# A change to a kernel

A Trainium2 kernel in Tile. Each change is traced through the code before it is run; then its result is given, and at the end why.

## The inputs

From the reference program:

~~~python
D_MODEL = 1024
BATCH = 1
SEQ = 256
DEPTH = 1
POOL_WIDTH = D_MODEL // 2
POOL_WINDOWS = (2, 4, 8, 16)
N_POOL_GROUPS = len(POOL_WINDOWS)
POOL_GROUP = POOL_WIDTH // N_POOL_GROUPS
N_HEADS = 8
HEAD_DIM = 64
ATTN_WIDTH = N_HEADS * HEAD_DIM
MOBA_BLOCK = 256
MOBA_TOPK = 3
Q_CHUNK = 32
D_FF = 4 * D_MODEL
N_BRANCHES = 2
IN_WIDTH = POOL_WIDTH + 3 * ATTN_WIDTH + N_BRANCHES * D_MODEL
EPS = 1e-6
NEG = -1e30
kernel_name = "hybrid_pool_moba_gated_block"
_drawn_inputs = setup_inputs
def setup_inputs(seed: int = 0) -> dict:
    key = jax.random.key(seed)
    ks = jax.random.split(key, 16)
    f32 = jnp.float32
    def nrm(k, shape, fan_in):
        return jax.random.normal(k, shape, f32) * (fan_in ** -0.5)
    def gain(k, shape):
        return 1.0 + 0.02 * jax.random.normal(k, shape, f32)
    L = DEPTH
    return {
        "x": jax.random.normal(ks[0], (BATCH, SEQ, D_MODEL), f32),
        "norm_mix_pre": gain(ks[1], (L, D_MODEL)),
        "w_in": nrm(ks[2], (L, D_MODEL, IN_WIDTH), D_MODEL),
        "b_gate": 0.01 * jax.random.normal(ks[3], (L, N_BRANCHES * D_MODEL), f32),
        "pool_w": nrm(ks[4], (L, N_POOL_GROUPS, POOL_GROUP, POOL_GROUP), POOL_GROUP),
        "pool_scale": gain(ks[5], (L, POOL_WIDTH)),
        "w_branch_pool": nrm(ks[6], (L, POOL_WIDTH, D_MODEL), POOL_WIDTH),
        "w_branch_attn": nrm(ks[7], (L, ATTN_WIDTH, D_MODEL), ATTN_WIDTH),
        "w_out": nrm(ks[8], (L, D_MODEL, D_MODEL), D_MODEL),
        "norm_mix_post": gain(ks[9], (L, D_MODEL)),
        "norm_mlp_pre": gain(ks[10], (L, D_MODEL)),
        "w_up": nrm(ks[11], (L, D_MODEL, D_FF), D_MODEL),
        "w_down": nrm(ks[12], (L, D_FF, D_MODEL), D_FF),
        "norm_mlp_post": gain(ks[13], (L, D_MODEL)),
    }
def setup_inputs(seed=0):
    import zlib
    import numpy as np
    out = dict(_drawn_inputs(seed))
    spreads = {}
    factors = {'norm_mix_pre': 3.095,
     'b_gate': 23.742,
     'pool_scale': 10.784,
     'norm_mix_post': 10.387,
     'norm_mlp_pre': 44.023,
     'norm_mlp_post': 54.194}
    for name, (base, spread) in spreads.items():
        noise = np.random.default_rng([zlib.crc32(name.encode()), seed]).standard_normal(out[name].shape)
        drawn = base * np.exp(spread * noise) if base else spread * noise
        out[name] = __import__('jax').numpy.asarray(drawn.astype(out[name].dtype))
    for name, factor in factors.items():
        out[name] = (out[name] * factor).astype(out[name].dtype)
    return out
~~~

## The kernel

This version passes the check below.

~~~python
from contextlib import ExitStack
import concourse.bass as bass
import concourse.tile as tile
from concourse import mybir
from concourse.masks import make_identity
from concourse._compat import with_exitstack
F32 = mybir.dt.float32
F32R = mybir.dt.float32r
BF16 = mybir.dt.bfloat16
AF = mybir.ActivationFunctionType
ALU = mybir.AluOpType
AX = mybir.AxisListType
ENG = mybir.EngineType
P = 128
D = 1024
S = 256
NT = S // P
KD = D // P
H = 8
DH = 64
PW = 512
AW = 512
NG = 4
DFF = 4096
EPS = 1e-6
QSCALE = DH ** -0.5
MASKED = -1e33
@with_exitstack
def hybrid_block(ctx: ExitStack, tc: tile.TileContext, x, norm_mix_pre, w_in, b_gate, pool_w, pool_scale,
                 w_branch_pool, w_branch_attn, w_out, norm_mix_post, norm_mlp_pre, w_up, w_down,
                 norm_mlp_post, out):
    nc = tc.nc
    ctx.enter_context(tc.manual_schedule(engines={ENG.PE, ENG.Activation, ENG.DVE, ENG.SP, ENG.Pool}))
    const = ctx.enter_context(tc.tile_pool(name="const", bufs=1))
    act = ctx.enter_context(tc.tile_pool(name="act", bufs=1))
    wraw = ctx.enter_context(tc.tile_pool(name="wraw", bufs=3))
    wspl = ctx.enter_context(tc.tile_pool(name="wspl", bufs=4))
    junk = ctx.enter_context(tc.tile_pool(name="junk", bufs=1))
    small = ctx.enter_context(tc.tile_pool(name="small", bufs=2))
    psum = ctx.enter_context(tc.tile_pool(name="psum", bufs=8, space=bass.MemoryType.PSUM))
    def bank(name):
        return psum.tile([P, 512], F32, tag="bank", name=name)
    mix = ExitStack()
    mixer = mix.enter_context(tc.tile_pool(name="mixer", bufs=1))
    fill = nc.const_aps.tensor(1.0, [P, P], BF16)
    busy = bank("busy")
    def keep_busy(n):
        for _ in range(n):
            nc.tensor.matmul(busy[:, 0:P], fill, fill, start=True, stop=True)
    keep_busy(26)
    eps = const.tile([P, 1], F32, name="eps")
    nc.vector.memset(eps, EPS)
    warm = const.tile([P, 1], F32, name="warm")
    nc.scalar.activation(warm, eps, AF.Sqrt)
    ident = const.tile([P, P], F32, name="ident")
    make_identity(nc, ident)
    class Block:
        def __init__(self, w, k0, nk, c0, n, name, by=None):
            self.w, self.k0, self.nk, self.c0, self.n, self.name, self.by = w, k0, nk, c0, n, name, by or nk
        def load(self, k=0):
            if k == 0:
                self.raw = wraw.tile([P, self.nk, self.n], F32, tag="raw", name=self.name + "_r")
            r0 = (self.k0 + k) * P
            nc.sync.dma_start(self.raw[:, k:k + self.by, :], self.w[
                r0:r0 + self.by * P, self.c0:self.c0 + self.n].rearrange("(k p) c -> p k c", p=P))
        def allot(self):
            self.hi = wspl.tile([P, self.nk, self.n], F32R, tag="hi", name=self.name + "_h")
            self.lo = wspl.tile([P, self.nk, self.n], F32R, tag="lo", name=self.name + "_l")
        def split_hi(self, k=0, eng=None):
            s = slice(k, k + self.by)
            if eng:
                eng.tensor_copy(self.hi[:, s, :], self.raw[:, s, :])
            else:
                nc.scalar.activation(self.hi[:, s, :], self.raw[:, s, :], AF.Copy)
        def split_lo(self, eng, k=0, c=slice(None)):
            s = slice(k, k + self.by)
            eng.tensor_tensor(self.lo[:, s, c], self.raw[:, s, c], self.hi[:, s, c].bitcast(F32), ALU.subtract)
        def split(self, shared):
            self.allot()
            for k in range(0, self.nk, self.by):
                self.split_piece(k, shared)
        def split_piece(self, k, shared, hi=None):
            cut = self.n * 11 // 16
            self.split_hi(k, hi)
            if shared:
                self.split_lo(nc.vector, k, slice(0, cut))
                self.split_lo(nc.gpsimd, k, slice(cut, self.n))
            else:
                self.split_lo(nc.vector, k)
        def load_all(self):
            for k in range(0, self.nk, self.by):
                self.load(k)
    NCH = DFF // 512
    order = []
    def group(w, c0, n, rows, name, by=None):
        nk = 2048 // n
        g = [Block(w, k0, nk, c0, n, f"{name}_{k0}", by) for k0 in range(rows.start, rows.stop, nk)]
        order.extend(g)
        return g
    all_k = range(0, KD)
    bv = [Block(w_in[0], k0, 4, PW + 2 * AW, 512, f"v_{k0}", by=1) for k0 in (0, 4)]
    bq = group(w_in[0], PW, 512, all_k, "q", by=2)
    bk = group(w_in[0], PW + AW, 512, all_k, "k")
    bp = group(w_in[0], 0, 512, all_k, "p")
    bg = [group(w_in[0], PW + 3 * AW + 512 * i, 512, all_k, f"g{i}") for i in range(4)]
    bb = [group(w[0], c * 512, 512, range(0, 4), f"b{n}{c}")
          for c in range(2) for n, w in (("p", w_branch_pool), ("a", w_branch_attn))]
    bo = group(w_out[0], 0, D, all_k, "o")
    bu, bd = [None] * NCH, [None] * NCH
    for j in (0, 1):
        bu[j] = group(w_up[0], j * 512, 512, all_k, f"up{j}")
    for j in range(NCH):
        bd[j] = group(w_down[0], 0, D, range(4 * j, 4 * j + 4), f"dn{j}")
        if j + 2 < NCH:
            bu[j + 2] = group(w_up[0], (j + 2) * 512, 512, all_k, f"up{j + 2}")
    done = [0, 0]
    shared = [b for g in bb + [bq, bo, bu[0], bu[1]] for b in g]
    def load_next():
        if done[0] < len(order):
            order[done[0]].load_all()
            done[0] += 1
    def next_block():
        done[1] += 1
        return order[done[1] - 1]
    def split_next(n=1):
        for _ in range(n):
            if done[1] < len(order):
                b = next_block()
                b.split(b in shared)
                load_next()
    x_sb = act.tile([P, NT, D], F32, name="x_sb")
    def load_x(t, n):
        c = slice(n * 512, (n + 1) * 512)
        nc.sync.dma_start(x_sb[:, t, c], x[0, t * P:(t + 1) * P, c])
    class Columns:
        def __init__(self, name, parts, tag):
            self.name, self.parts = name, parts
            self.n = sum(n for _, n in parts)
            self.row = mixer.tile([self.n, P], F32, tag=tag, name=name + "_row")
            self.col = const.tile([P, self.n], F32, name=name + "_col")
        def load(self):
            at = 0
            for src, n in self.parts:
                nc.sync.dma_start(self.row[at:at + n, :], src[0].rearrange("(k p) -> k p", p=P))
                at += n
        def turn(self):
            ps = bank(self.name + "_ps")
            nc.tensor.transpose(ps[:, 0:self.n], self.row, ident[0:self.n, 0:self.n])
            nc.vector.tensor_copy(self.col, ps[:, 0:self.n])
        def __getitem__(self, k):
            return self.col[:, k:k + 1]
    g_mix = Columns("g_mix", [(norm_mix_pre, KD)], "oTh")
    others = Columns("others", [(norm_mlp_pre, KD), (pool_scale, NG), (b_gate, 16)], "oTl")
    G_MLP, P_SCALE, B_GATE = 0, KD, KD + NG
    load_x(0, 0)
    load_x(0, 1)
    g_mix.load()
    crossed = [0, 4, 1, 5, 2, 6, 3, 7]
    for k in crossed:
        bv[k // 4].load(k % 4)
    load_x(1, 0)
    load_x(1, 1)
    load_next()
    others.load()
    dist = const.tile([P, 384], F32, name="dist")
    nc.gpsimd.iota(dist[:, 0:256], pattern=[[1, 256]], base=-P, channel_multiplier=-1,
                   allow_small_or_imprecise_dtypes=True)
    nc.gpsimd.iota(dist[:, 256:384], pattern=[[1, P]], base=0, channel_multiplier=-1,
                   allow_small_or_imprecise_dtypes=True)
    nc.gpsimd.affine_select(out=dist[:, 0:256], in_=dist[:, 0:256], compare_op=ALU.is_ge, fill=MASKED,
                            base=P, pattern=[[-1, 256]], channel_multiplier=1)
    nc.gpsimd.affine_select(out=dist[:, 256:384], in_=dist[:, 256:384], compare_op=ALU.is_ge, fill=MASKED,
                            base=0, pattern=[[-1, P]], channel_multiplier=1)
    def mm3(ps, whl, rhl, start, stop):
        (wh, wl), (rh, rl) = whl, rhl
        nc.tensor.matmul(ps, wh, rh, start=start, stop=False, skip_group_check=True)
        nc.tensor.matmul(ps, wh, rl, start=False, stop=False, skip_group_check=True)
        nc.tensor.matmul(ps, wl, rh, start=False, stop=stop, skip_group_check=True)
    def mm3_wide(pss, xhl, whl, start, stop):
        (xh, xl), (wh, wl) = xhl, whl
        for n, ps in enumerate(pss):
            c = slice(n * 512, (n + 1) * 512)
            nc.tensor.matmul(ps, xh, wh[:, c], start=start, stop=False, skip_group_check=True)
            nc.tensor.matmul(ps, xh, wl[:, c], start=False, stop=False, skip_group_check=True)
        for n, ps in enumerate(pss):
            c = slice(n * 512, (n + 1) * 512)
            nc.tensor.matmul(ps, xl, wh[:, c], start=False, stop=stop, skip_group_check=True)
    def tokens(hl, k, t):
        c = slice(t * P, (t + 1) * P)
        return hl[0][:, k, c], hl[1][:, k, c]
    def wide(blocks, k):
        b = blocks[k // 2]
        return b.hi[:, k % 2, :], b.lo[:, k % 2, :]
    def narrow(blocks, k, c=slice(0, 512)):
        b = blocks[k // 4]
        return b.hi[:, k % 4, c], b.lo[:, k % 4, c]
    def two(ps):
        return ps.rearrange("p (n s) -> p n s", n=2)
    def halves():
        return [(n, slice(n * 512, (n + 1) * 512)) for n in range(2)]
    def sumsq_act(src, ss, scale=1.0):
        o = junk.tile([P, 512], BF16, name="scr_a")[:, 0:src.shape[1]]
        nc.scalar.activation(o, src, AF.Square, scale=scale, accum_out=ss)
    def sumsq_dve(src, ss):
        o = junk.tile([P, 512], BF16, name="scr_v")[:, 0:src.shape[1]]
        nc.vector.scalar_tensor_tensor(o, src, 1.0, src, op0=ALU.mult, op1=ALU.mult, accum_out=ss)
    def sumsq(src, ss):
        sumsq_act(src[:, 0:512], ss[:, 0:1])
        sumsq_act(src[:, 512:768], ss[:, 1:2])
        sumsq_dve(src[:, 768:D], ss[:, 2:3])
    def rstd(ss, rr):
        m = small.tile([P, 1], F32, name="m")
        nc.vector.tensor_scalar(m, ss[:, 0:1], ss[:, 1:2], ss[:, 2:3], op0=ALU.add, op1=ALU.add)
        yield
        sq = small.tile([P, 1], F32, name="sq")
        nc.scalar.activation(sq, m, AF.Sqrt, bias=eps, scale=1.0 / D)
        v = small.tile([P, 1], F32, name="v")
        nc.vector.tensor_scalar(v, m, -0.5 / D, -0.5 * EPS, op0=ALU.mult, op1=ALU.add)
        yield
        r = small.tile([P, 1], F32, name="r")
        nc.vector.reciprocal(r, sq)
        a = small.tile([P, 1], F32, name="nwt")
        nc.vector.scalar_tensor_tensor(a, r, r, v, op0=ALU.mult, op1=ALU.mult)
        nc.vector.scalar_tensor_tensor(rr, a, 1.5, r, op0=ALU.add, op1=ALU.mult)
        yield
    def run(chain):
        for _ in chain:
            pass
    def turn(src, k4, name):
        ps = bank(name)
        for j in range(4):
            nc.tensor.transpose(ps[:, j * P:(j + 1) * P], src[:, (4 * k4 + j) * P:(4 * k4 + j + 1) * P], ident)
        return ps
    def scaled_parts(hl, k, t, ps, gain):
        c = slice(t * P, (t + 1) * P)
        v = ps[:, (k % 4) * P:(k % 4 + 1) * P]
        hi, lo = hl[0][:, k, c], hl[1][:, k, c]
        nc.scalar.activation(hi, v, AF.Copy, scale=gain)
        nc.vector.scalar_tensor_tensor(lo, v, gain, hi.bitcast(F32), op0=ALU.mult, op1=ALU.subtract)
    def turned_parts(hl, t, ps, g):
        for k in crossed:
            scaled_parts(hl, k, t, ps[k // 4], g(k))
    def parts(hi, lo, v):
        nc.scalar.activation(hi, v, AF.Copy)
        nc.vector.tensor_tensor(lo, v, hi.bitcast(F32), ALU.subtract)
    v_sb = mixer.tile([P, NT, AW], F32, name="v_sb")
    xs = act.tile([P, NT, D], F32, tag="xs", name="xs")
    u = tuple(act.tile([P, KD, S], F32R, tag=f"uT_{i}", name=f"u{i}") for i in "hl")
    v_sb = mixer.tile([P, NT, AW], F32, name="v_sb")
    u = tuple(act.tile([P, KD, S], F32R, tag=f"uT_{i}", name=f"u{i}") for i in "hl")
    rr = [const.tile([P, 1], F32, name=f"rr{t}") for t in range(NT)]
    def norm_x(t):
        ss = small.tile([P, 3], F32, name="ss")
        sumsq(x_sb[:, t, :], ss)
        yield
        yield from rstd(ss, rr[t])
    def turn_x(t):
        return [turn(x_sb[:, t, :], k4, f"x_ps{t}{k4}") for k4 in range(2)]
    def u_parts(k, t, ps):
        scaled_parts(u, k, t, ps[k // 4], g_mix[k])
    vps = [bank(f"v_ps{t}") for t in range(NT)]
    def v_rows(t, k, first, last):
        mm3(vps[t], tokens(u, k, t), narrow(bv, k), first, last)
    V, G = nc.vector, nc.gpsimd
    for b in bv:
        b.allot()
    xT = [turn(x_sb[:, 0, :], 0, "x_ps00")]
    g_mix.turn()
    xT.append(turn(x_sb[:, 0, :], 1, "x_ps01"))
    keep_busy(14)
    x1T = []
    for i, k in enumerate(crossed):
        u_parts(k, 0, xT)
        bv[k // 4].split_piece(k % 4, True)
        if i == 4:
            load_next()
        if i == KD - 1:
            x1T.append(turn(x_sb[:, 1, :], 0, "x_ps10"))
        v_rows(0, k, i == 0, i == KD - 1)
    load_next()
    x1T.append(turn(x_sb[:, 1, :], 1, "x_ps11"))
    for i, k in enumerate(crossed):
        u_parts(k, 1, x1T)
        v_rows(1, k, i == 0, i == KD - 1)
        if i == 3:
            for b in bq:
                b.allot()
            bq[0].split_piece(0, True)
    done[1] += 2
    bq[0].split_piece(2, True, nc.vector)
    bq[1].split_piece(0, True)
    bq[1].split_piece(2, True, nc.vector)
    load_next()
    load_next()
    others.turn()
    pw = const.tile([P, NG, P], F32, name="pw")
    nc.sync.dma_start(pw, pool_w[0].rearrange("g c d -> c g d"))
    spread = mixer.tile([P, S], F32, tag="pt0", name="spread")
    rrow = const.tile([P, S], F32, name="rrow")
    def norms_x():
        chains = [norm_x(t) for t in range(NT)]
        for c in chains:
            next(c)
        bk[0].allot()
        bk[0].split_hi()
        for _ in range(3):
            for c in chains:
                next(c)
        for t in range(NT):
            nc.vector.tensor_scalar(spread[:, t * P:(t + 1) * P], ident, 0.0, rr[t], op0=ALU.mult, op1=ALU.add)
        bk[0].split_lo(nc.vector)
        done[1] += 1
        load_next()
    def evac_v():
        for t in range(NT):
            nc.scalar.activation(v_sb[:, t, :], vps[t], AF.Copy, scale=rr[t])
    def turn_factors():
        rps = bank("rr_ps")
        for t in range(NT):
            nc.tensor.transpose(rps[:, t * P:(t + 1) * P], spread[:, t * P:(t + 1) * P], ident)
        nc.vector.tensor_copy(rrow, rps[:, 0:S])
    def by_token(dst, ps):
        nc.vector.tensor_tensor(dst, two(ps), rrow[:, None, :].to_broadcast([P, 2, S]), ALU.mult)
    prob = mixer.tile([P, H, 384], F32, tag="prob", name="prob")
    def fill_slopes(heads, eng):
        for h in heads:
            eng.tensor_scalar(prob[:, h, :], dist, 2.0 ** (-8.0 * (h + 1) / H), None, op0=ALU.mult)
    def features(blocks, f2, evac, name, ahead=2):
        ps = bank(f"{name}_ps{f2}")
        for j in range(2):
            c = slice((2 * f2 + j) * P, (2 * f2 + j + 1) * P)
            for k in range(KD):
                mm3(ps[:, j * S:(j + 1) * S], narrow(blocks, k, c), (u[0][:, k, :], u[1][:, k, :]), k == 0, k == KD - 1)
        if f2 == 0:
            split_next(ahead)
        evac(2 * f2, ps)
    stacked = mixer.tile([P, 2 * H, S], F32R, tag="sg", name="stacked")
    q2, k2 = stacked[:, 0:H, :], stacked[:, H:2 * H, :]
    ql = mixer.tile([P, 4, S], F32R, tag="q_yh", name="ql")
    own = [slice(i * DH, (i + 1) * DH) for i in range(2)]
    def evac_q(f, ps):
        v = two(ps)
        for i in range(2):
            hs = slice(2 * f + i, 2 * f + i + 3, 2)
            r, other = own[i], own[1 - i]
            nc.scalar.activation(q2[r, hs, :], v[r], AF.Copy, scale=QSCALE)
            nc.gpsimd.dma_start(q2[other, hs, :], q2[r, hs, :])
            nc.vector.scalar_tensor_tensor(ql[r, f:f + 2, :], v[r], QSCALE, q2[r, hs, :].bitcast(F32),
                                           op0=ALU.mult, op1=ALU.subtract)
    def evac_k(f, ps):
        v = mixer.tile([P, 2, S], F32, tag=f"pt{1 + f // 2}", name=f"k{f}")
        by_token(v, ps)
        for i in range(2):
            hs = slice(2 * f + i, 2 * f + i + 3, 2)
            r, other = own[i], own[1 - i]
            nc.scalar.activation(k2[r, hs, :], v[r], AF.Copy)
            nc.vector.tensor_tensor(k2[other, hs, :], v[r], k2[r, hs, :].bitcast(F32), ALU.subtract)
    norms_x()
    fill_slopes(range(4), nc.gpsimd)
    features(bq, 0, evac_q, "q", 1)
    evac_v()
    features(bq, 1, evac_q, "q")
    turn_factors()
    fill_slopes(range(4, H), nc.gpsimd)
    features(bk, 0, evac_k, "k")
    features(bk, 1, evac_k, "k")
    nmax = mixer.tile([P, H, 2], F32, name="nmax")
    ssum = mixer.tile([P, 2, H], F32, name="ssum")
    rsum = mixer.tile([P, 2, H], F32, name="rsum")
    spans = ((1, 0, 256), (0, 256, 384))
    def scores(hp):
        pss = [bank(f"s_ps{2 * hp + i}") for i in range(2)]
        for i in range(2):
            h, r = 2 * hp + i, own[i]
            for t in (1, 0):
                c, o = slice(t * P, (t + 1) * P), pss[i][:, (1 - t) * S:(2 - t) * S]
                nc.tensor.matmul(o, q2[:, h, c], k2[:, h, :], start=True, stop=False, skip_group_check=True)
                nc.tensor.matmul(o, ql[r, hp, c], k2[r, h, :], start=False, stop=True, skip_group_check=True)
        for i in range(2):
            h = 2 * hp + i
            for t, a, b in spans:
                nc.vector.scalar_tensor_tensor(prob[:, h, a:b], pss[i][:, a:b], rr[t], prob[:, h, a:b],
                                               op0=ALU.mult, op1=ALU.add)
        hs = slice(2 * hp, 2 * hp + 2)
        for t, a, b in spans:
            nc.vector.tensor_reduce(nmax[:, hs, t], prob[:, hs, a:b], axis=AX.X, op=ALU.max, negate=True)
        for h in range(2 * hp, 2 * hp + 2):
            for t, a, b in spans:
                nc.scalar.activation(prob[:, h, a:b], prob[:, h, a:b], AF.Exp, bias=nmax[:, h, t:t + 1],
                                     accum_out=ssum[:, t, h:h + 1])
    pTs = {}
    def turn_probs(hp):
        for h in range(2 * hp, 2 * hp + 2):
            pp = bank(f"t_ps{h}")
            nc.tensor.transpose(pp[:, 0:P], prob[:, h, 256:384], ident)
            nc.tensor.transpose(pp[:, P:2 * P], prob[:, h, 0:P], ident)
            nc.tensor.transpose(pp[:, 2 * P:3 * P], prob[:, h, P:2 * P], ident)
            pTs[h] = mixer.tile([P, 384], F32, tag="pT", name=f"pT{h}", bufs=4)
            nc.scalar.activation(pTs[h], pp[:, 0:384], AF.Copy)
    def attend(po, hp):
        for h in range(2 * hp, 2 * hp + 2):
            c = slice(h * DH, (h + 1) * DH)
            nc.tensor.matmul(po[0][:, c], pTs[h][:, 0:P], v_sb[:, 0, c], start=True, stop=True, skip_group_check=True)
            nc.tensor.matmul(po[1][:, c], pTs[h][:, P:2 * P], v_sb[:, 0, c], start=True, stop=False,
                             skip_group_check=True)
            nc.tensor.matmul(po[1][:, c], pTs[h][:, 2 * P:3 * P], v_sb[:, 1, c], start=False, stop=True,
                             skip_group_check=True)
    o_sb = mixer.tile([P, NT, AW], F32, name="o_sb")
    oT = tuple(mixer.tile([P, 4, S], F32R, tag=f"oT{i}", name=f"oT{i}") for i in "hl")
    def attended(po):
        nc.vector.reciprocal(rsum, ssum)
        for t in range(NT):
            nc.vector.tensor_tensor(o_sb[:, t, :].rearrange("p (h d) -> p h d", h=H),
                                    po[t].rearrange("p (h d) -> p h d", h=H),
                                    rsum[:, t, :, None].to_broadcast([P, H, DH]), ALU.mult)
    def turn_attended():
        for t in range(NT):
            c = slice(t * P, (t + 1) * P)
            ps = turn(o_sb[:, t, :], 0, f"ot_ps{t}")
            parts(oT[0][:, :, c], oT[1][:, :, c], ps.rearrange("p (f s) -> p f s", f=4))
    PAD = 16
    pt = [mixer.tile([P, NG, PAD + S], F32, tag=f"pt{i}", name=f"pt{i}") for i in range(3)]
    for i in range(3):
        nc.gpsimd.memset(pt[i][:, :, 0:PAD], 0.0)
    rc = const.tile([P, NG, PAD], F32, name="rc")
    nc.gpsimd.iota(rc, pattern=[[0, NG], [1, PAD]], base=1, channel_multiplier=0, allow_small_or_imprecise_dtypes=True)
    for g in range(NG):
        nc.gpsimd.tensor_scalar(rc[:, g, :], rc[:, g, :], float(2 << g), None, op0=ALU.min)
    def evac_p(f, ps):
        by_token(pt[0][:, f:f + 2, PAD:], ps)
    yT = []
    def pool(g):
        src, dst, sh = pt[0 if g == 0 else 1 + (g + 1) % 2], pt[1 + g % 2], 1 << g
        nc.vector.tensor_tensor(dst[:, g:, PAD:], src[:, g:, PAD:], src[:, g:, PAD - sh:PAD + S - sh], ALU.add)
        y = dst[:, g, :]
        nc.vector.tensor_tensor(y[:, PAD:2 * PAD], y[:, PAD:2 * PAD], rc[:, g, :], ALU.mult)
        nc.vector.tensor_tensor(y[:, PAD:2 * PAD], y[:, PAD:2 * PAD], pt[0][:, g, PAD:2 * PAD], ALU.subtract)
        nc.vector.scalar_tensor_tensor(y[:, 2 * PAD:], y[:, 2 * PAD:], 1.0 / (2 << g), pt[0][:, g, 2 * PAD:],
                                       op0=ALU.mult, op1=ALU.subtract)
        yT.append(y[:, PAD:])
    yp = []
    def split_pool():
        parts(pws[0], pws[1], pw)
        for g in range(NG):
            nc.scalar.activation(ys[0][:, g, :], yT[g], AF.Copy)
            nc.gpsimd.tensor_tensor(ys[1][:, g, :], yT[g], ys[0][:, g, :].bitcast(F32), ALU.subtract)
    def pool_project(g2):
        if not yp:
            yp.extend(mixer.tile([P, NG, S], F32R, tag=t, name=t[2:]) for t in ("q_yh", "k_yl"))
        ps = bank(f"y_ps{g2}")
        for j in range(2):
            g = 2 * g2 + j
            mm3(ps[:, j * S:(j + 1) * S], (pws[0][:, g, :], pws[1][:, g, :]), (ys[0][:, g, :], ys[1][:, g, :]),
                True, True)
        for j in range(2):
            g = 2 * g2 + j
            v, sc = ps[:, j * S:(j + 1) * S], others[P_SCALE + g]
            nc.scalar.activation(yp[0][:, g, :], v, AF.Copy, scale=sc)
            nc.vector.scalar_tensor_tensor(yp[1][:, g, :], v, sc, yp[0][:, g, :].bitcast(F32),
                                           op0=ALU.mult, op1=ALU.subtract)
    def gates(i, f2):
        def evac(f, ps):
            c = 4 * i + f
            by_token(sg[:, c:c + 2, :], ps)
            for j in range(2):
                nc.scalar.activation(sg[:, c + j, :], sg[:, c + j, :], AF.Sigmoid, bias=others[B_GATE + c + j])
        features(bg[i], f2, evac, f"g{i}")
    scores(0)
    scores(1)
    features(bp, 0, evac_p, "p")
    po = [bank(f"o_ps{t}") for t in range(NT)]
    turn_probs(0)
    features(bp, 1, evac_p, "p")
    turn_probs(1)
    scores(2)
    scores(3)
    sg = mixer.tile([P, 16, S], F32, tag="sg", name="sg")
    nc.vector.reciprocal(rc, rc)
    pool(0)
    pool(1)
    gates(0, 0)
    attend(po, 0)
    attend(po, 1)
    pool(2)
    pool(3)
    gates(0, 1)
    turn_probs(2)
    turn_probs(3)
    gates(1, 0)
    attend(po, 2)
    attend(po, 3)
    attended(po)
    ys_pws = mixer.tile([P, 2, NG, S + P], F32R, tag="prob", name="ys_pws")
    ys = [ys_pws[:, i, :, 0:S] for i in range(2)]
    pws = [ys_pws[:, i, :, S:S + P] for i in range(2)]
    gates(1, 1)
    turn_attended()
    split_pool()
    gates(2, 0)
    pool_project(0)
    gates(2, 1)
    pool_project(1)
    def broadcast(src, name):
        t = const.tile([P, D], F32, name=name)
        nc.sync.dma_start(t, bass.AP(tensor=src.tensor, offset=src.offset, ap=[[0, P], [1, D]]))
        return t
    g_mix_post = broadcast(norm_mix_post[0], "g_mix_post")
    g_mlp_post = broadcast(norm_mlp_post[0], "g_mlp_post")
    gates(3, 0)
    gates(3, 1)
    nc.scalar.activation(warm, eps, AF.Sqrt)
    m = tuple(act.tile([P, KD, S], F32R, tag=f"uT_{i}", name=f"m{i}") for i in "hl")
    for c in range(2):
        for f2 in range(2):
            f = 4 * c + 2 * f2
            pp, pa = bank(f"bp_ps{f}"), bank(f"ba_ps{f}")
            sp, sa = sg[:, f:f + 2, :], sg[:, 8 + f:10 + f, :]
            for ps, w, y, g in ((pp, bb[2 * c], yp, sp), (pa, bb[2 * c + 1], oT, sa)):
                for j in range(2):
                    cs = slice((2 * f2 + j) * P, (2 * f2 + j + 1) * P)
                    for k in range(4):
                        mm3(ps[:, j * S:(j + 1) * S], narrow(w, k, cs), (y[0][:, k, :], y[1][:, k, :]), k == 0, k == 3)
                nc.vector.tensor_tensor(g, two(ps), g, ALU.mult)
                if ps is pp and (c, f2) == (1, 1):
                    split_next()
            nc.gpsimd.tensor_tensor(sp, sp, sa, ALU.add)
            if c == 0 or f2 == 1:
                split_next()
            parts(m[0][:, f:f + 2, :], m[1][:, f:f + 2, :], sp)
            if c == 0:
                split_next()
    mix.close()
    work = ctx.enter_context(tc.tile_pool(name="work", bufs=2))
    h_sb = work.tile([P, NT, D], F32, name="h_sb", bufs=1)
    u2 = tuple(work.tile([P, KD, S], F32R, name=f"u2{i}", bufs=1) for i in "hl")
    def gained(dst, ps, g, c):
        nc.vector.tensor_tensor(dst[:, c], ps, g[:, c], ALU.mult)
    def out_proj(t, ks, pss, n=None):
        for k in ks:
            if n is None:
                mm3_wide(pss, tokens(m, k, t), wide(bo, k), k == 0, k == KD - 1)
            else:
                h, l = wide(bo, k)
                c = slice(n * 512, (n + 1) * 512)
                mm3(pss[n], tokens(m, k, t), (h[:, c], l[:, c]), k == 0, k == KD - 1)
    def resid(t, pss, meanwhile=None):
        h = h_sb[:, t, :]
        ss = small.tile([P, 3], F32, name="ss")
        rr = small.tile([P, 1], F32, name="rr")
        nc.gpsimd.memset(ss[:, 2:3], 0.0)
        sumsq_act(pss[0], ss[:, 0:1])
        gained(h, pss[0], g_mix_post, slice(0, 512))
        sumsq_act(pss[1], ss[:, 1:2])
        chain = rstd(ss, rr)
        next(chain)
        next(chain)
        gained(h, pss[1], g_mix_post, slice(512, D))
        if meanwhile:
            meanwhile()
        run(chain)
        for n, c in halves():
            nc.vector.scalar_tensor_tensor(h[:, c], h[:, c], rr, x_sb[:, t, c], op0=ALU.mult, op1=ALU.add)
    def split_on_pool():
        b = next_block()
        b.allot()
        b.split_hi()
        b.split_lo(nc.gpsimd)
        load_next()
    r2 = [const.tile([P, 1], F32, name=f"r2_{t}") for t in range(NT)]
    def row_factor(t):
        ss = small.tile([P, 3], F32, name="ss")
        rr = small.tile([P, 1], F32, name="rr")
        sumsq(h_sb[:, t, :], ss)
        run(rstd(ss, rr))
        nc.vector.tensor_tensor(r2[t], rr, rr, ALU.mult)
    def up_parts(j):
        return tuple(work.tile([P, 4, S], F32R, tag=f"a{i}", name=f"a{i}{j}") for i in "hl")
    def squared_relu(ps, name):
        r = work.tile([P, 512], F32, tag="relu", name="relu" + name)
        nc.scalar.activation(r, ps, AF.Relu)
        a = work.tile([P, 512], F32, tag="a", name="a" + name)
        nc.vector.tensor_tensor(a, ps, r, ALU.mult)
        return a
    a0 = up_parts(0)
    def up_tokens(t, ks, ps):
        for k in ks:
            mm3(ps, tokens(u2, k, t), narrow(bu[0], k), k == 0, k == 7)
    def up_turned(t, a):
        ps = turn(a, 0, f"ut_ps{t}")
        c = slice(t * P, (t + 1) * P)
        parts(a0[0][:, :, c], a0[1][:, :, c], ps.rearrange("p (f s) -> p f s", f=4))
    def up_half(j, f2, a):
        ps = bank(f"up_ps{j}_{f2}")
        for i in range(2):
            cs = slice((2 * f2 + i) * P, (2 * f2 + i + 1) * P)
            for k in range(KD):
                mm3(ps[:, i * S:(i + 1) * S], narrow(bu[j], k, cs), (u2[0][:, k, :], u2[1][:, k, :]),
                    k == 0, k == KD - 1)
        if f2 == 0:
            split_next(2)
        q = two(squared_relu(ps, f"{j}_{f2}"))
        parts(a[0][:, 2 * f2:2 * f2 + 2, :], a[1][:, 2 * f2:2 * f2 + 2, :], q)
    po = [[bank(f"wo_ps{t}{n}") for n in range(2)] for t in range(NT)]
    def g_mlp(k):
        return others[G_MLP + k]
    out_proj(0, range(KD), po[0])
    resid(0, po[0])
    out_proj(1, range(4), po[1])
    split_next()
    split_on_pool()
    hT = [turn(h_sb[:, 0, :], k4, f"h_ps0{k4}") for k4 in range(2)]
    turned_parts(u2, 0, hT, g_mlp)
    out_proj(1, range(4, KD - 2), po[1])
    for n in range(2):
        out_proj(1, range(KD - 2, KD), po[1], n)
    resid(1, po[1], split_on_pool)
    p0 = bank("up_ps0_0")
    up_tokens(0, range(KD - 2), p0)
    hT = [turn(h_sb[:, 1, :], 0, "h_ps10")]
    up_tokens(0, range(KD - 2, KD - 1), p0)
    hT.append(turn(h_sb[:, 1, :], 1, "h_ps11"))
    up_tokens(0, range(KD - 1, KD), p0)
    turned_parts(u2, 1, hT, g_mlp)
    at = squared_relu(p0, "0_0")
    p1 = bank("up_ps0_1")
    up_tokens(1, crossed, p1)
    split_next()
    up_turned(0, at)
    row_factor(0)
    at = squared_relu(p1, "0_1")
    a1 = up_parts(1)
    up_half(1, 0, a1)
    up_turned(1, at)
    row_factor(1)
    up_half(1, 1, a1)
    pd = [[bank(f"d_ps{t}{n}") for n in range(2)] for t in range(NT)]
    o_out = work.tile([P, NT, D], F32, name="o_out", bufs=1)
    def finish(t):
        o = o_out[:, t, :]
        ss = small.tile([P, 3], F32, name="ss")
        rr = small.tile([P, 1], F32, name="rr")
        def gain(a, b):
            nc.vector.scalar_tensor_tensor(o[:, a:b], pd[t][a // 512][:, a % 512:a % 512 + b - a], r2[t],
                                           g_mlp_post[:, a:b], op0=ALU.mult, op1=ALU.mult)
        nc.gpsimd.memset(ss[:, 2:3], 0.0)
        sumsq_act(pd[t][0], ss[:, 0:1], r2[t])
        gain(0, 512)
        sumsq_act(pd[t][1], ss[:, 1:2], r2[t])
        chain = rstd(ss, rr)
        next(chain)
        next(chain)
        gain(512, 768)
        nc.scalar.activation(o[:, 768:D], pd[t][1][:, 256:512], AF.Copy, scale=r2[t])
        nc.gpsimd.tensor_tensor(o[:, 768:D], o[:, 768:D], g_mlp_post[:, 768:D], ALU.mult)
        run(chain)
        for a, b in ((0, 384), (384, 768), (768, D)):
            nc.vector.scalar_tensor_tensor(o[:, a:b], o[:, a:b], rr, h_sb[:, t, a:b], op0=ALU.mult, op1=ALU.add)
            nc.sync.dma_start(out[0, t * P:(t + 1) * P, a:b], o[:, a:b])
    prev, nxt = a0, a1
    for j in range(NCH):
        last = j == NCH - 1
        for t, k in [(t, k) for t in range(NT) for k in range(4)]:
            if last and t == NT - 1:
                continue
            mm3_wide(pd[t], tokens(prev, k, t), wide(bd[j], k), j == 0 and k == 0, last and k == 3)
        split_next(2)
        if last:
            break
        if j + 2 < NCH:
            a = up_parts(j + 2)
            up_half(j + 2, 0, a)
            up_half(j + 2, 1, a)
        else:
            a = None
        prev, nxt = nxt, a
    finish(0)
    for n, c in halves():
        for k in range(4):
            h, l = wide(bd[-1], k)
            mm3(pd[1][n], tokens(prev, k, 1), (h[:, c], l[:, c]), False, k == 3)
    finish(1)
_INS = ["x", "norm_mix_pre", "w_in", "b_gate", "pool_w", "pool_scale", "w_branch_pool", "w_branch_attn", "w_out",
        "norm_mix_post", "norm_mlp_pre", "w_up", "w_down", "norm_mlp_post"]
_OUTS = [((1, S, D), "float32")]
def kernel(**inputs):
    import numpy as _np
    import concourse.bacc as _bacc
    import concourse.tile as _tile
    from concourse import mybir as _mybir
    from concourse.bass_utils import run_bass_kernel_spmd as _run
    nc = _bacc.Bacc("TRN2", target_bir_lowering=False, num_devices=1)
    arrays, args = {}, []
    for name in _INS:
        a = _np.ascontiguousarray(inputs[name])
        arrays[f"in_{name}_dram"] = a
        args.append(nc.dram_tensor(f"in_{name}_dram", a.shape, _mybir.dt.from_np(a.dtype), kind="ExternalInput").ap())
    for i, (shape, dtype) in enumerate(_OUTS):
        dt = _mybir.dt.from_np(_np.dtype(dtype))
        args.append(nc.dram_tensor(f"out_{i}_dram", shape, dt, kind="ExternalOutput").ap())
    with _tile.TileContext(nc) as tc:
        hybrid_block(tc, *args)
    r = _run(nc, [arrays], core_ids=[0])
    got = tuple(r.results[0][f"out_{i}_dram"] for i in range(len(_OUTS)))
    return got[0]
~~~

## The check

Each version is built for the chip and then run in the instruction-level simulator with its race detector on. The run must end, and the outputs must be finite and agree with the reference within bounds. A version can fail by a data race, a semaphore race, a deadlock, NaN or inf, wrong values, a read of memory that it has not written, or a refusal by the build. The simulator fills memory that was never written with NaN and refuses most reads of bytes that still belong to an earlier tile. Tile gives a tile its slot at its first write; tiles of one tag take their slots in the order in which the code first writes them, while other ready work may be reordered; a deadlock over slots is found when the kernel is built.

## Change 1, to the kernel above

~~~diff
--- before.py
+++ after.py
@@ -325,15 +325,19 @@
     def fill_slopes(heads, eng):
         for h in heads:
             eng.tensor_scalar(prob[:, h, :], dist, 2.0 ** (-8.0 * (h + 1) / H), None, op0=ALU.mult)
-    def features(blocks, f2, evac, name, ahead=2):
+    def features(blocks, f2, evac, name, ahead=2, early=None):
         ps = bank(f"{name}_ps{f2}")
         for j in range(2):
             c = slice((2 * f2 + j) * P, (2 * f2 + j + 1) * P)
             for k in range(KD):
                 mm3(ps[:, j * S:(j + 1) * S], narrow(blocks, k, c), (u[0][:, k, :], u[1][:, k, :]), k == 0, k == KD - 1)
+        if early:
+            early(2 * f2, ps)
         if f2 == 0:
             split_next(ahead)
-        evac(2 * f2, ps)
+        if evac:
+            evac(2 * f2, ps)
+        return ps
     stacked = mixer.tile([P, 2 * H, S], F32R, tag="sg", name="stacked")
     q2, k2 = stacked[:, 0:H, :], stacked[:, H:2 * H, :]
     ql = mixer.tile([P, 4, S], F32R, tag="q_yh", name="ql")
@@ -362,8 +366,8 @@
     features(bq, 1, evac_q, "q")
     turn_factors()
     fill_slopes(range(4, H), nc.gpsimd)
-    features(bk, 0, evac_k, "k")
-    features(bk, 1, evac_k, "k")
+    features(bk, 0, None, "k", early=evac_k)
+    k_ps1 = features(bk, 1, None, "k")
     nmax = mixer.tile([P, H, 2], F32, name="nmax")
     ssum = mixer.tile([P, 2, H], F32, name="ssum")
     rsum = mixer.tile([P, 2, H], F32, name="rsum")
@@ -461,12 +465,15 @@
     def gates(i, f2):
         def evac(f, ps):
             c = 4 * i + f
-            by_token(sg[:, c:c + 2, :], ps)
             for j in range(2):
                 nc.scalar.activation(sg[:, c + j, :], sg[:, c + j, :], AF.Sigmoid, bias=others[B_GATE + c + j])
-        features(bg[i], f2, evac, f"g{i}")
+        def early(f, ps):
+            by_token(sg[:, 4 * i + f:4 * i + f + 2, :], ps)
+        features(bg[i], f2, evac, f"g{i}", early=early)
+    nc.scalar.activation(warm, eps, AF.Exp)
     scores(0)
     scores(1)
+    evac_k(2, k_ps1)
     features(bp, 0, evac_p, "p")
     po = [bank(f"o_ps{t}") for t in range(NT)]
     turn_probs(0)
~~~

### Trace

1. The hunks in order.
 - `features` gains `early` and a `None`-able `evac`, and returns `ps`. It touches one PSUM bank of tag "bank" per call.
 - `features(bk, 0, None, "k", early=evac_k)` runs `evac_k` before `split_next`. `k_ps1 = features(bk, 1, None, "k")` evacuates nothing.
 - `gates` moves `by_token` into `early` and leaves the sigmoids in `evac`. It touches `sg`, tag "sg".
 - `nc.scalar.activation(warm, eps, AF.Exp)` is new, on the [P, 1] tile `warm`.
 - `evac_k(2, k_ps1)` now comes after `scores(1)`. It touches tags "pt2" and "sg" (`stacked`) and the bank of `k_ps1`.

2. `features`, first trip with `early`: f2=0, j=0 and 1, k=0..7 fill columns 0:256 and 256:512 of the bank. Then `early(0, ps)` reads it, after the last `mm3` in code order. Tile tracks that read-after-write on the bank, so moving it ahead of `split_next` alters only the position on DVE and ScalarE. For `bq` and `bp`, `early` is `None` and `evac` is given, as before. For `bk` with f2=1 both are `None`, and the bank keeps its sums. This hunk closes by itself.

3. Which heads does the early half of K cover? `hs = slice(2 * f + i, 2 * f + i + 3, 2)`: f=0 gives heads 0,2 and 1,3; f=2 gives 4,6 and 5,7. `scores(0)` reads `k2[:, h, :]` for h=0,1 and `scores(1)` for h=2,3. Both partition halves are written: `k2[r, hs, :]` by ScalarE and `k2[other, hs, :]` by DVE. `q2` for all heads and `ql[r, hp, c]` for hp=0,1 come from `evac_q(0)` and `evac_q(2)`, still earlier. So no score reads an unwritten head; `scores(2)`, the first reader of heads 4 and 5, comes after the delayed call.

4. Is PSUM exhausted while `k_ps1` waits? Open banks at that point are `k_ps1` plus `s_ps0` to `s_ps3`, five of eight. `vps` was read by `evac_v`, and `busy` has no later reader. The next request is `p_ps0`, after `evac_k(2)` in the code. The count fits.

5. `gates`: the `early` closure writes `sg[:, 4*i+f:4*i+f+2, :]`, the same slice as c=4*i+f; the sigmoids then read and overwrite it. With i=0, f2=0 the slice is 0:2; with i=3, f2=1 it is 14:16. DVE write then ScalarE read is a tracked dependency, and `split_next` between them touches other tiles. `sg` is bound before the first `gates(0, 0)`. This holds.

6. The `warm` activation: input `eps` was memset at the start, output is a [P, 1] const tile, and exp of 1e-6 is finite. It is a legal ScalarE instruction, and `warm` has no data consumer. Nothing follows from it.

7. Now the tile inside `evac_k`: `v = mixer.tile([P, 2, S], F32, tag=f"pt{1 + f // 2}", name=f"k{f}")`. For f=0 the tag is "pt1", for f=2 it is "pt2". `mixer` has bufs=1, so each tag owns a single slot. Who else uses "pt2"? `pt = [mixer.tile([P, NG, PAD + S], F32, tag=f"pt{i}", name=f"pt{i}") for i in range(3)]`, so `pt[2]` does.

8. The order of first writes in "pt2". Before the change: tile `k2` by `by_token(v, ps)` inside `features(bk, 1, ...)`, then `nc.gpsimd.memset(pt[i][:, :, 0:PAD], 0.0)` with i=2. After it: the memset loop is at body level, printed above `pool`, `gates` and the calls `scores(0)`, `scores(1)`, `evac_k(2, k_ps1)`. So the memset of `pt[2]` is now the first write of the tag and takes the only slot. The write of `v` in `evac_k(2)` comes second. For contrast, "pt0" (`spread`, then `pt[0]`) and "pt1" (`k0`, then `pt[1]`) keep their order.

9. When can `pt[2]` give the slot back? Its release depends on all its accessors. `pool(1)` has dst = `pt[1 + 1 % 2]` = `pt[2]`. `pool(2)` reads src = `pt[1 + 3 % 2]` = `pt[2]`, and `pool(3)` writes `pt[2]` again. Finally `yT[1]` and `yT[3]` are views of `pt[2]`, read in `split_pool`. All of these stand after `evac_k(2, k_ps1)` in the code.

10. Does the delayed `v` wait for them, and do they wait for it? On DVE, `by_token(v, ps)` needs the slot, while `pool(1)` sits later on DVE, an engine named in `manual_schedule`. The Trainium skill describes VectorE's queue as strict FIFO, so an instruction ahead that never starts blocks those behind it. That is already a cycle.

11. Could other ready work be reordered to break it? A data cycle remains without any queue order. `split_pool` writes `ys`, which are views of `ys_pws`, tag "prob". `ys_pws` needs the slot of `prob`, which is released only after `scores(2)`, `scores(3)` and their `turn_probs`. `scores(2)` reads `k2[:, 4, :]` and `k2[:, 5, :]`, which `evac_k(2)` produces from `v`. So `v` waits for `pt[2]`, `pt[2]` waits for `split_pool`, `split_pool` waits for `prob`, and `prob` waits for `v`. No order of ready work satisfies this.

12. Could the slot instead be shared silently, giving a stale read? Each tag has one slot and a new tile takes it only once the earlier one is released, so the write blocks instead of overlapping. Neither a race nor a bad read gets a chance to come first.

13. Weighing: steps 2 to 6 closed, with sound head indices and bank count. The one fault is the reversed first-write order in tag "pt2" with one slot; it is certain on every schedule and is met when slots are assigned. The forecast is a deadlock over the "pt2" slot, found when the kernel is built.

Verdict before the run: it deadlocks (chance of passing: 2 in 100).

### Result

The version deadlocked.

~~~text
DeadlockException: Deadlock detected!
Tile g1_4_r_751 (needed by I-752, InstDMACopy from kernel.py::64) is waiting for a slot of tag 'raw' of pool 'wraw' (bufs=3); all of that tag's slots are held by g0_0_r_444, g0_4_r_576, g1_0_r_582.
Tile k2_692 (needed by I-693, InstTensorTensor from kernel.py::323) is waiting for a slot of tag 'pt2' of pool 'mixer' (bufs=1); all of that tag's slots are held by pt2_641.
If the tiles on a line above must be live at the same time, raise bufs= for their tag or give some of them another tag.
  line 707, in kernel: with _tile.TileContext(nc) as tc:
~~~

## Trying a fix

Step 8 found it: `k2_692` is the delayed `v`, `pt2_641` is `pt[2]`, holding the single slot of 'pt2' (bufs=1). The 'raw' line (bufs=3) follows: `g0_0` is split behind that stall. The `memset` loop must follow `evac_k(2, k_ps1)`, which stays delayed.

~~~diff
--- before.py
+++ after.py
@@ -425,6 +425,4 @@
     PAD = 16
     pt = [mixer.tile([P, NG, PAD + S], F32, tag=f"pt{i}", name=f"pt{i}") for i in range(3)]
-    for i in range(3):
-        nc.gpsimd.memset(pt[i][:, :, 0:PAD], 0.0)
     rc = const.tile([P, NG, PAD], F32, name="rc")
     nc.gpsimd.iota(rc, pattern=[[0, NG], [1, PAD]], base=1, channel_multiplier=0, allow_small_or_imprecise_dtypes=True)
@@ -475,4 +473,6 @@
     scores(1)
     evac_k(2, k_ps1)
+    for i in range(3):
+        nc.gpsimd.memset(pt[i][:, :, 0:PAD], 0.0)
     features(bp, 0, evac_p, "p")
     po = [bank(f"o_ps{t}") for t in range(NT)]
~~~

`v` takes "pt2" first again, and its readers all precede the `memset` of `pt[2]`. The pads are still zeroed before `evac_p` and `pool(0)`. No tile or byte is added, and `k_ps1` with four score banks makes five of eight. The Pool queue may wait at the `memset`, but only on earlier work. The remaining risk is a hidden ordering fault, which looks small. Chance of passing: 93 in 100.

The patched version passed the check.

The pass confirms the reversed order as the fault and, in the simulator only, not on a chip, shows no second fault behind it. The patch cures it, gives up no part of the change and needs no more space. "The `memset` loop must follow" is too wide: only the memset of `pt[2]` shares a tag with `v`, so moving that one alone is another place to mend, not run.

## Why change 1 failed

The rule that decides the case comes from the check's text: Tile gives a tile its slot at its first write, and tiles of one tag are first written in the order of the code. In the passing kernel `features(bk, 1, evac_k, "k")` wrote and used up `v` before the memset loop, so the single slot passed from `v` to `pt[2]`.

On a chip. The build stops while the instructions are being ordered, so no program exists and nothing reaches a chip.

The trace in hindsight. Steps 7 to 9 decided it: the shared tag, its one slot, the reversed first writes and the late release of `pt[2]`. Step 11 closed the circle through `prob` independently of DVE order, so the DVE argument of step 10 was not needed.

Steps 7 and 12 are too wide: they give every tag of `mixer` one slot, but `pT` is made with bufs=4. For `pt2` and `prob` the statement holds, so the verdict stands.

The message confirms the holder and waiter of step 8. It does not print the path through `prob`, which rests on the code, and the trace did not foresee its line on tag `raw`. The pass of the patched version settles, in the simulator, that moving `by_token` into `early`, the added `warm` activation and keeping `k_ps1` open do not together fail the check.

To carry over. When a call is moved later, list every tile it first writes and check whether the first writes of other tiles of the same tag (a padding memset included) now come ahead of it. The build deadlocks if those tiles take every slot of the tag and the release it needs waits for the moved call, through data or through the order of an engine's queue.
